# A change to a kernel

A Trainium2 kernel in raw Bass. Each change is traced through the code before it is run; then its result is given, and at the end why.

## The inputs

From the reference program:

~~~python
D_MODEL = 1024
BATCH = 1
SEQ = 1024
DEPTH = 1
D_MIX = D_MODEL
HY_WIDTH = D_MIX // 4
LRU_WIDTH = D_MIX // 4
MLA_HEADS = 8
MLA_V_DIM = (D_MIX - HY_WIDTH - LRU_WIDTH) // MLA_HEADS
MLA_NOPE_DIM = MLA_V_DIM
MLA_ROPE_DIM = MLA_V_DIM // 2
MLA_KV_LORA = 4 * MLA_V_DIM
MLA_Q_LORA = 12 * MLA_V_DIM
ROPE_THETA = 10000.0
Q_BLOCK = 128
HY_ORDER = 2
HY_SHORT_CONV = 3
HY_POS_EMB = 33
HY_FILTER_FFN = 64
HY_FAST_DECAY = 0.3
HY_SLOW_DECAY = 1.5
HY_DECAY_TARGET = 1e-2
LRU_BLOCKS = 4
LRU_BLOCK_WIDTH = LRU_WIDTH // LRU_BLOCKS
LRU_CONV = 4
LRU_C = 8.0
N_EXPERTS = 16
EC_CAPACITY_FACTOR = 2
EXPERT_FF = D_MODEL
EPS = 1e-5
IN_SIZES = [(HY_ORDER + 1) * HY_WIDTH, LRU_WIDTH, LRU_WIDTH, MLA_Q_LORA, MLA_KV_LORA, MLA_ROPE_DIM]
N_IN = sum(IN_SIZES)
IN_SPLITS = [int(v) for v in np.cumsum(IN_SIZES)[:-1]]
kernel_name = "hybrid_hyena_rglru_mla_ecmoe_encoder"
F32 = jnp.float32
~~~

The reference program's inputs, by name, type and shape:

~~~text
x: float32 [1, 1024, 1024]
ln_in_g: float32 [1024]
ln_in_b: float32 [1024]
w_in: float32 [1, 1024, 2336]
hy_conv_w: float32 [1, 3, 768]
hy_conv_b: float32 [1, 768]
hy_ffn_w1: float32 [1, 33, 64]
hy_ffn_b1: float32 [1, 64]
hy_sin_f1: float32 [1, 64]
hy_ffn_w2: float32 [1, 64, 64]
hy_ffn_b2: float32 [1, 64]
hy_sin_f2: float32 [1, 64]
hy_ffn_w3: float32 [1, 64, 1024]
hy_skip: float32 [1, 2, 256]
lru_conv_w: float32 [1, 4, 256]
lru_conv_b: float32 [1, 256]
lru_wa: float32 [1, 2, 4, 64, 64]
lru_ba: float32 [1, 2, 256]
lru_wx: float32 [1, 2, 4, 64, 64]
lru_bx: float32 [1, 2, 256]
lru_lambda: float32 [1, 2, 256]
mla_q_norm_g: float32 [1, 768]
mla_w_uq: float32 [1, 768, 768]
mla_kv_norm_g: float32 [1, 256]
mla_w_ukv: float32 [1, 256, 1024]
group_norm_g: float32 [1, 1024]
w_out: float32 [1, 1024, 1024]
ln_mix_g: float32 [1, 1024]
ln_mix_b: float32 [1, 1024]
router_w: float32 [1, 1024, 16]
exp_w_gate: float32 [1, 16, 1024, 1024]
exp_w_up: float32 [1, 16, 1024, 1024]
exp_w_down: float32 [1, 16, 1024, 1024]
ln_ffn_g: float32 [1, 1024]
ln_ffn_b: float32 [1, 1024]
~~~

## The kernel

This version passes the check below. Parts that the changes do not touch are left out, as marked.

~~~python
import numpy as np
import concourse.bass as bass
from concourse import mybir
from contextlib import ExitStack
F32 = mybir.dt.float32
F32R = mybir.dt.float32r
U32 = mybir.dt.uint32
ALU = mybir.AluOpType
ACT = mybir.ActivationFunctionType
AX = mybir.AxisListType
P = 128
D = 1024
T = 1024
# ... lines 14 to 22 left out
NE, CAP = 16, 2 * T // 16
# ... lines 24 to 27 left out
SCALE = float(DQ) ** -0.5
# ... lines 29 to 41 left out
    both = np.tile(np.concatenate([np.eye(DR), rot[0:DR, 0:DR]], axis=1), (P // DR, 1))
# ... lines 43 to 70 left out
def encoder(nc, A, out):
    ctx = ExitStack()
    with ctx:
# ... lines 74 to 77 left out
        psum = ctx.enter_context(nc.psum_tensor("psum", [P, 8 * HALF], F32))
# ... lines 79 to 98 left out
        def bank(b, n=1, p0=0, p1=P):
# ... lines 100 to 124 left out
        idxf_t, gate_t = mem(728, NE), mem(744, NE)
        idx_t = mem(760, NE).bitcast(U32)
        idx_e = mem(704, 4).bitcast(U32)
        gate_e = mem(778, 2)
# ... lines 129 to 205 left out
        best, idxs = mem(10192, 4, CAP, p1=NE2), mem(10704, CAP, p1=NE2).bitcast(U32)
# ... lines 207 to 252 left out
        s_topk, s_idxp, s_idxc = sem("topk_done"), sem("idx_turned"), sem("idx_ready")
        s_wc, s_wcu = [sem(f"expert_w_ld{c}") for c in range(WC)], sem("expert_w_used")
        s_ie, s_xe = sem("expert_idx"), [sem(f"xe_gathered{i}") for i in range(2)]
# ... lines 256 to 268 left out
            def link(ins):
                count[0] += 1
                ins.then_inc(chain, 1)
                eng.wait_ge(chain, count[0])
# ... lines 273 to 488 left out
        def _(pool):
            link = links(pool, s_pool)
            pool.memset(eps, EPS).then_inc(s_eps, 1)
            for nt in range(8):
# ... lines 493 to 497 left out
                pool.tensor_tensor(hf[:, nt, 1, :], fwd, bwd, ALU.subtract).then_inc(s_hab, 1)
# ... lines 499 to 509 left out
            def head_low(h, part):
                pool.wait_ge(s_qkh, 2 * h + 3 + part)
                if part == 0:
                    _, lo, hi = qs[h % 2]
                    pool.tensor_tensor(lo[0:DQ, :], q_at[h // 4][:, h % 4, :], hi[0:DQ, :], ALU.subtract).then_inc(s_qkp, 1)
                else:
                    _, lo, hi = ks[h % 2]
                    pool.tensor_tensor(lo[0:DV, :], k_at[h // 4][:, h % 4, :], hi[0:DV, :], ALU.subtract).then_inc(s_qkp, 1)
# ... lines 518 to 525 left out
                    pool.wait_ge(s_pa, adds_done(n) - 1)
                total = p_pair[q % 2]
                pool.tensor_tensor(total, p_at[:, (n - 1) % 4, :] if opening else total, p_at[:, n % 4, :], ALU.add).then_inc(s_pa, 1)
            OPENS = [sum(SETS[:m]) for m in range(N_SET)]
            for h in range(NH):
                for n in range(TT * h, TT * h + TT):
                    if n % TT not in OPENS and n + 1 < N_UNIT:
                        add_probs(n)
                    if n == 3:
                        head_low(1, 0)
                        head_low(1, 1)
                    if h and h + 1 < NH and n % TT in (1, 3):
                        head_low(h + 1, n % TT // 2)
                    if n in WOUT_AT:
                        k = WOUT_AT.index(n)
                        _, lo, hi = wout[k]
                        pool.wait_ge(s_woh, k + 1)
                        w = wout_in[:, k % 2, :]
                        pool.wait_ge(s_qkp, min(2 * h + 1 + (n % TT >= 3), 2 * NH - 2))
                        pool.tensor_tensor(lo, w, hi, ALU.subtract).then_inc(s_wol, 1)
                    if n in GROUPS_AT:
                        m = GROUPS_AT.index(n)
                        g, c = divmod(m, 2)
                        pool.wait_ge(s_yh, m + 1)
                        pool.tensor_tensor(y_lo[g][:, c, :], (yT_hy, hs)[g][:, c, :], y_hi32[g][:, c, :], ALU.subtract).then_inc(s_yl, 1)
            def heads_out_low(i):
                pool.wait_ge(s_oh, i + 1)
                if i >= 2:
                    pool.wait_ge(s_mix, i - 1)
                pool.tensor_tensor(ya_lo[:, i % 2], yT_at[:, :, P * i:P * i + P], ya_hi32[:, i % 2], ALU.subtract).then_inc(s_ol, 1)
            def add_heads_squares(i):
                pool.wait_ge(s_sq, SUMS + i + 1)
                o = o_sq[:, i % 2]
                link(pool.tensor_tensor(o[:, 0:2], o[:, 0:2], o[:, 2:4], ALU.add))
                pool.tensor_tensor(o[:, 0], o[:, 0], o[:, 1], ALU.add).then_inc(s_sqa, 1)
            def residual(i):
                res = xres[:, i % 2, :]
                pool.wait_ge(s_xh[i % 2], 32 + 16 * (i // 2 + 1))
                link(pool.tensor_tensor(res, res, gin, ALU.mult))
                pool.tensor_tensor(res, res, bin_, ALU.add).then_inc(s_res, 1)
            pool.wait_ge(s_qro, 2)
            pool.memset(rw, 0.0).then_inc(s_zero, 1)
            pool.wait_ge(s_gb, 32)
            residual(0)
            heads_out_low(0)
            heads_out_low(1)
            residual(1)
            add_heads_squares(1)
            for i in range(2, TT):
                residual(i)
                heads_out_low(i)
                add_heads_squares(i)
            def gather_first(e):
                pool.indirect_dma_start(xe[:, e, :], None, x1_dram,
                                        bass.IndirectOffsetOnAxis(ap=idx_t[:, e:e + 1], axis=0)).then_inc(s_xe[e], 16)
            def gather(e, n):
                copied, col = 2 * e + 2, slice(e, e + 1) if isinstance(e, int) else bass.ds(e, 1)
                pool.tensor_copy(idx_e[:, n:n + 1], idx_t[:, col]).then_inc(s_ie, 1)
                pool.tensor_copy(gate_e[:, n % 2:n % 2 + 1], gate_t[:, col]).then_inc(s_ie, 1)
                pool.wait_ge(s_ie, copied)
                if not isinstance(e, int):
                    pool.tensor_tensor(idle[:, 0:1], eps, eps, ALU.add)
                pool.indirect_dma_start(xe[:, n % 2, :], None, x1_dram,
                                        bass.IndirectOffsetOnAxis(ap=idx_e[:, n:n + 1], axis=0)).then_inc(s_xe[n % 2], 16)
            def finish(e, n, more):
                pool.wait_ge(s_yea, e + 1)
                pool.wait_ge(s_yev, e + 1)
                if more:
                    gather(e + 2, (n + 2) % 4)
                if not (isinstance(e, int) and e == 0):
                    pool.wait_ge(s_sc, 16 * e)
                if not isinstance(e, int):
                    pool.tensor_tensor(idle[:, 1:2], eps, eps, ALU.add)
                pool.indirect_dma_start(acc_dram, bass.IndirectOffsetOnAxis(ap=idx_e[:, n:n + 1], axis=0),
                                        ye[:, n % 2, :], None, compute_op=ALU.add).then_inc(s_sc, 16)
            for c in range(WS):
                _, lo, hi = wsplit[c]
                pool.wait_ge(s_whi, c + 1)
                pool.tensor_tensor(flat(lo), wraw[:, c], flat(hi), ALU.subtract).then_inc(s_wlo, 1)
            for i in range(2):
# ... lines 606 to 615 stand in the diff
            with pool.Fori(0, (NE - 4) // 4) as group:
                for i in range(2, 6):
                    finish(4 * group + i, i % 4, True)
            finish(NE - 2, (NE - 2) % 4, False)
            pool.wait_ge(s_gff, 16 * 12 + 48)
            for i in range(TT):
                pool.wait_ge(s_fn, i + 1)
                pool.tensor_tensor(fin[:, i, :], fin[:, i, :], bff, ALU.add).then_inc(s_fo, 1)
        @block.scalar
        def _(act):
            link = links(act, s_act)
            a = act.activation
            def sines(layer):
                for j in range(2):
                    act.wait_ge(s_arg, 2 * layer + j + 1)
                    h = slice(HALF * j, HALF * j + HALF)
                    a((h1, h2)[layer][:, h], warg[:, h], ACT.Sin).then_inc(s_sin, 1)
            def in_root(i):
                act.wait_ge(s_st, i + 1)
                a(sd[:, i % 2:i % 2 + 1], mv[:, i % 2, 1:2], ACT.Sqrt, bias=eps).then_inc(s_sd, 1)
            def x_copy(p, k):
                if k == 0:
                    act.wait_ge(s_xp, 2 * p + 2)
                a(xT[:, k, 256 * p:256 * p + 256], bank(turn_bank(p) + k // 2)[:, 256 * (k % 2):256 * (k % 2) + 256], ACT.Identity,
                  scale=par[:, C_LG + k:C_LG + k + 1], bias=par[:, C_LB + k:C_LB + k + 1]).then_inc(s_xT, 1)
            act.wait_ge(s_eps, 1)
            in_root(0)
            in_root(1)
            act.wait_ge(s_parc, 1)
            for p in range(TT // 2):
                for half in range(2):
                    if 2 * p + 2 + half < TT:
                        in_root(2 * p + 2 + half)
                    for k in range(4 * half, 4 * half + 4):
                        x_copy(p, k)
            def hy_copy(m):
                act.wait_ge(s_ut, 2 * m + 1)
                a(g_hy[:, m // 2, :, 0, P * (m % 2):P * (m % 2) + P],
                  bank(hy_bank(m)).rearrange("p (i c) -> p i c", i=4), ACT.Copy).then_inc(s_uta, 1)
            def hy_centre(m):
                act.wait_ge(s_pj, m + 1)
                if m >= 2:
                    act.wait_ge(s_ut, 2 * m - 2)
                y = bank(proj_bank(m), 2)
                for dst, src in ((u_hy[:, m % 2, 0:HALF], y[:, HALF:]), (reverse(m, 0, HALF), y[:, 0:HALF])):
                    ins = a(dst, src, ACT.Identity, scale=par[:, C_HYW + 6 + m:C_HYW + 7 + m], bias=par[:, C_HYB + m:C_HYB + m + 1])
                ins.then_inc(s_pja, 1)
            hy_centre(0)
            hy_centre(1)
            sines(0)
            hy_copy(0)
            sines(1)
            hy_centre(2)
            hy_copy(1)
            hy_centre(3)
            hy_copy(2)
            hy_centre(4)
            hy_copy(3)
            hy_copy(4)
            hy_centre(5)
            hy_copy(5)
            for jt in range(4):
                act.wait_ge(s_dft, jt + 1)
                if jt:
                    act.wait_ge(s_kf, 4 * jt)
                a(fodd[:, 0, :], bank(spectra_bank(jt) + 1), ACT.Copy).then_inc(s_fodd, 1)
                a(fodd[:, 1, :], bank(spectra_bank(jt) + 3), ACT.Copy).then_inc(s_fodd, 1)
            def x_high(k):
                a(x_hi[k][0], xT[:, k, :], ACT.Copy).then_inc(s_xhi, 1)
            def w_high(i):
                c = chunk_of(i)
                act.wait_ge(*LOADED[c])
                if i >= I_KV:
                    act.wait_ge(s_pj, W_HIGH_FREE[i - I_KV])
                a(w_hi[i - I_LG][0], split_low(i)[1], ACT.Copy).then_inc(s_ph, 1)
            def odd_copies(o):
                for i in range(4):
                    act.wait_ge(s_inv, 4 * o + i + 1)
                    if i or o:
                        act.wait_ge(s_z, 4 * o + i)
# ... lines 696 to 886 left out
                act.wait_ge(s_ssq, ROWS + i + 1)
                a(asd[:, i:i + 1], bank(7)[:, i:i + 1], ACT.Sqrt, scale=1.0 / (NH * DV), bias=eps).then_inc(s_rsd, 1)
            heads_out(0)
            heads_out(1)
            def router_exp(i):
                act.wait_ge(s_rm, i + 1)
                a(aff[:, i % 4, 32 * (i // 4):32 * (i // 4) + NE], bank(6)[:, NE * (i % 2):NE * (i % 2) + NE], ACT.Exp, bias=rmx[:, i % 2:i % 2 + 1],
                  accum_out=rsm[:, i % 2:i % 2 + 1]).then_inc(s_re, 1)
            def x1_copy(i):
                act.wait_ge(s_x1p, 2 * i + 1)
                if i >= 2:
                    act.wait_ge(s_lg, i - 1)
                a(x1T[i % 2][:, 0:HALF], bank(4), ACT.Copy).then_inc(s_x1ta, 1)
            def logit_copy(i):
                act.wait_ge(s_lp, i + 1)
                if i >= 2:
                    act.wait_ge(s_lg, i - 1)
                a(lg_part[:, i % 2, :], bank(7)[:, P + P * (i % 2):2 * P + P * (i % 2)], ACT.Copy).then_inc(s_lc, 1)
            def mix_root(i):
                act.wait_ge(s_st, TT + i + 1)
                a(sd[:, i % 2:i % 2 + 1], mv[:, i % 2, 1:2], ACT.Sqrt, bias=eps).then_inc(s_sd, 1)
            def acc_start(i):
                act.wait_ge(s_x1, x1_count(i))
                if i >= 2:
                    act.wait_ge(s_acst[i % 2], 16 * (i // 2))
                a(accb[:, i % 2, :], x1t[:, i % 2, :], ACT.Copy, scale=ALPHA).then_inc(s_acc, 1)
                act.wait_ge(s_acc, i + 1)
                act.dma_start(acc_tok[:, i, :], accb[:, i % 2, :]).then_inc(s_acst[i % 2], 16)
            for i in range(TT):
                heads_root(i)
                if i >= 2:
                    router_exp(i - 2)
                if i:
                    x1_copy(i - 1)
                    logit_copy(i - 1)
                if i + 2 < TT:
                    heads_out(i + 2)
                mix_root(i)
                if i + 1 < TT:
                    acc_start(i)
            router_exp(TT - 2)
            x1_copy(TT - 1)
            router_exp(TT - 1)
            acc_start(TT - 1)
            def high(e, c):
                act.wait_ge(s_wc[c], 16 * e + 16)
                if not (isinstance(e, int) and WC * e + c < WS):
                    act.wait_ge(s_wcu, WC * e + (c + 1 - WS))
                a(flat(wsplit[c % WS][0]), wraw[:, c], ACT.Copy).then_inc(s_whi, 1)
            def turned(dst, b, bank_, event, n, done):
                act.wait_ge(event, n)
                a(flat(dst[0])[:, HALF * b:HALF * b + HALF], bank(bank_), ACT.Copy).then_inc(done, 1)
            def expert(e, slot, first, last):
                for c in range(WC):
                    ahead = c + WS - 1
                    if (ahead < WC or not last) and not (first and slot == 0 and ahead < WS):
                        high(e + ahead // WC, ahead % WC)
                    if c in (1, 5):
                        act.wait_ge(s_wcu, WC * e + (c + 1))
                        a(sil[:, c // 4, :], bank(c // 2), ACT.Silu).then_inc(s_sil, 1)
                    if c in (5, 8):
                        turned(hidT, c // 8, 4, s_ht, 2 * e + c // 8 + 1, s_hta)
                    if c in (7, 9) and not last:
                        turned(xeT, c // 9, 5, s_xep, 2 * e + 2 + c // 9 + 1, s_xea)
                    if c >= 10 and last:
                        act.wait_ge(s_wcu, WC * e + (c + 1))
                        cols = slice(HALF * (c - 10), HALF * (c - 10) + HALF)
                        a(yef[0][:, cols], bank(c - 4), ACT.Copy, scale=gate_e[:, slot:slot + 1]).then_inc(s_yea, 1)
                    elif c == 10:
                        act.wait_ge(s_wcu, WC * e + 11)
                        if not first:
                            act.wait_ge(s_sc, 16 * e - 16)
                        a(ye[:, slot, 0:HALF], bank(6), ACT.Copy, scale=gate_e[:, slot:slot + 1]).then_inc(s_yea, 1)
            for i in range(2):
                act.wait_ge(s_x1st[i], 16 * TT // 2)
            act.wait_ge(s_lg, TT)
            act.wait_ge(s_mixu, TT)
            act.wait_ge(s_x1, TT + 1)
            for c in range(WS):
                high(0, c)
            act.wait_ge(s_idxc, 1)
            for b in range(2):
                turned(xeT, b, 4 + b, s_xep, b + 1, s_xea)
            expert(0, 0, True, False)
            expert(1, 1, True, False)
            with act.Fori(2, NE - 2, 2) as e:
                expert(e, 0, False, False)
                expert(e + 1, 1, False, False)
            expert(NE - 2, 0, False, False)
            expert(NE - 1, 1, False, True)
            for i in range(TT):
                act.wait_ge(s_st, 2 * TT + i + 1)
                a(sd[:, i % 2:i % 2 + 1], mv[:, i % 2, 1:2], ACT.Sqrt, bias=eps).then_inc(s_sd, 1)
                act.wait_ge(s_fi, i + 1)
                act.wait_ge(s_fg, i + 1)
                a(fin[:, i, :], fin[:, i, :], ACT.Copy, scale=fin_rstd[:, i:i + 1]).then_inc(s_fn, 1)
        @block.tensor
        def _(pe):
            mm = pe.matmul
            def x_turn(i):
                pe.wait_ge(s_xn, i + 1)
                if i == 2:
                    pe.wait_ge(s_parc, 2)
                if i in (4, 6):
                    pe.wait_ge(s_xT, (8, 24)[i // 6])
                for k in range(KT):
                    c0 = 256 * (k % 2) + P * (i % 2)
                    ins = pe.transpose(bank(turn_bank(i // 2) + k // 2)[:, c0:c0 + P], xr_in[:, i, P * k:P * k + P], ident)
                ins.then_inc(s_xp, 1)
            pe.wait_ge(s_tab, 16)
            x_turn(0)
            pe.wait_ge(s_par, 16 * 16)
            pe.transpose(bank(0)[:, 0:N_PAR], prow, ident[0:N_PAR, 0:N_PAR]).then_inc(s_parT, 1)
            pe.transpose(bank(1, p1=FFN)[:, 0:4], frow, ident[0:4, 0:4]).then_inc(s_parT, 1)
            for i in range(1, TT // 2):
                x_turn(i)
            def project_half(i, j):
                c = chunk_of(i)
                at = PROJ[i][0] - CHUNKS[c][0]
                pe.wait_ge(*LOADED[c])
                for k in range(KT):
                    if i == 0:
                        pe.wait_ge(s_xT, 8 + max(k + 1, 2) + 16 * j)
                    ins = mm(bank(proj_bank(i) + j), win_w[c][:, k, at:at + P], xT[:, k, HALF * j:HALF * j + HALF], start=(k == 0), stop=(k == KT - 1))
                return ins
            project_half(0, 0)
            x_turn(4)
            x_turn(5)
            project_half(1, 0)
            x_turn(6)
            x_turn(7)
            project_half(0, 1).then_inc(s_pj, 1)
            pe.wait_ge(s_tab, 16 * 6)
            for j in range(2):
                mm(bank(6 + j, p1=FFN), w1, pos_t[:, HALF * j:HALF * j + HALF], start=True, stop=True).then_inc(s_fmm, 1)
            project_half(1, 1).then_inc(s_pj, 1)
            def taps_filter(nt):
                if nt == 0:
                    pe.wait_ge(s_sin, 4)
                else:
                    pe.wait_ge(s_hw, nt)
                for d in range(2):
                    ins = mm(bank(6 + d), h2[:, P * nt:P * nt + P], w3[:, HALF * d:HALF * d + HALF], start=True, stop=True)
                ins.then_inc(s_f3, 1)
            def spectra(jt):
                if jt >= 2:
                    pe.wait_ge(s_kf, 4 * (jt - 1))
                for b, mat, part in ((2, fs, 1), (3, fs, 1), (0, fc, 0), (1, fc, 0)):
                    pe.wait_ge(s_hab, 4 + 4 * (b % 2))
                    if jt == 0 and b < 2:
                        pe.wait_ge((s_uta, s_utv)[b], N_HY - 1)
                    if jt == 1 and b < 2:
                        pe.wait_ge((s_uta, s_utv)[b], N_HY)
                    for n in range(4):
                        nt = 4 * (b % 2) + n
                        ins = mm(bank(spectra_bank(jt) + b), mat[:, nt, P * jt:P * jt + P], hf[:, nt, part, :], start=(n == 0), stop=(n == 3))
                    if jt == 0 and b == 0:
                        hy_turn(N_HY - 1)
                ins.then_inc(s_dft, 1)
            def project(i, k0=0, k1=KT):
                c = chunk_of(i)
                c0, w = PROJ[i]
                at = c0 - CHUNKS[c][0]
                before = proj_before(i)
                if k0 == 0:
                    pe.wait_ge(*LOADED[c])
# ... lines 1053 to 1418 left out
            def mix_half(b0, j, k, high, low, first, last):
                out_, cols = bank(b0 + j), slice(HALF * j, HALF * j + HALF)
                mm(out_, high, wout[k][0][:, cols], start=first, stop=False)
                mm(out_, high, wout[k][1][:, cols], start=False, stop=False)
                return mm(out_, low, wout[k][0][:, cols], start=False, stop=last)
            def mix(b0, k, high, low, first, last):
                mix_half(b0, 0, k, high, low, first, last)
                return mix_half(b0, 1, k, high, low, first, last)
# ... lines 1427 to 1476 left out
            pe.wait_ge(s_topk, 1)
            for i in range(4):
                ins = pe.transpose(bank(4)[:, NE2 * i:NE2 * i + NE2], best[:, i, :], ident[0:NE2, 0:NE2])
# ... lines 1480 to 1493 left out
            def expert(e, slot, last):
                zero = isinstance(e, int) and e == 0
                for c in range(WC):
# ... lines 1497 to 1510 left out
                    first, last_k = k0 == 0, k0 + 3
# ... lines 1512 to 1527 left out
            pe.wait_ge(s_idxc, 1)
# ... lines 1529 to 1537 left out
            pe.wait_ge(s_topk, 2)
# ... lines 1539 to 1553 left out
        def _(v):
            link = links(v, s_dve)
            stt, tt, ts = v.scalar_tensor_tensor, v.tensor_tensor, v.tensor_scalar
            def sine_args(layer):
                for j in range(2):
                    w, n = warg[:, HALF * j:HALF * j + HALF], turns[:, HALF * j:HALF * j + HALF]
                    v.wait_ge(s_fmm, 2 * layer + j + 1)
                    link(ts(w, bank(6 + j, p1=FFN), fpar[:, 2 * layer:2 * layer + 1], fpar[:, 2 * layer + 1:2 * layer + 2], ALU.add, ALU.mult))
                    link(ts(n, w, 1.0 / (2.0 * np.pi), MAGIC, ALU.mult, ALU.add))
                    link(ts(n, n, MAGIC, None, ALU.subtract))
                    link(stt(w, n, -TWO_PI_HI, w, ALU.mult, ALU.add))
                    link(stt(w, n, -TWO_PI_LO, w, ALU.mult, ALU.add))
                    ts(w, w, PI_IN, -PI_IN, ALU.min, ALU.max).then_inc(s_arg, 1)
# ... lines 1567 to 1570 left out
            def norm_rows(x, root, inv, mv_):
                link(v.reciprocal(inv, root))
                return ts(x, x, mv_[:, 0:1], inv, ALU.subtract, ALU.mult)
# ... lines 1574 to 1637 left out
            def fold(z):
                tt(pm[:, 0], z[:, :, 0, :], z[:, :, 1, :], ALU.add)
                tt(pm[:, 1], z[:, :, 0, :], z[:, :, 1, :], ALU.subtract).then_inc(s_fold, 1)
# ... lines 1641 to 1643 left out
            for jt in range(4):
                b0 = spectra_bank(jt)
                v.wait_ge(s_fodd, 2 * jt + 2)
                for part in range(2):
                    even, oddp = by_order(bank(b0 + 2 * part)), by_order(fodd[:, part, :])
                    tt(kf[:, :, jt, part, :], even, oddp, ALU.add).then_inc(s_kf, 1)
                    if part == 0:
                        tt(kf[:, :, 4 + jt, part, :], even, oddp, ALU.subtract).then_inc(s_kf, 1)
                    else:
                        tt(kf[:, :, 4 + jt, part, :], oddp, even, ALU.subtract).then_inc(s_kf, 1)
# ... lines 1654 to 1660 left out
            def conv(o, z):
                if o:
                    fold(z)
                for f in range(8):
# ... lines 1665 to 1680 left out
                    tt(y[:, 0:HYW], t1[:, 0:HYW], t2[:, 0:HYW], ALU.subtract)
# ... lines 1682 to 1684 left out
                for i in range(4):
# ... lines 1686 to 1689 left out
                    link(tt(s[:, 1, :], s[:, 1, :], odd, ALU.subtract))
# ... lines 1691 to 1697 left out
            def x_low(k):
# ... lines 1699 to 1703 left out
                tt(x_lo[k], xT[:, k, :], x_hi[k][1], ALU.subtract).then_inc(s_xlo, 1)
            def w_low(i):
                lo, raw = split_low(i)
                v.wait_ge(s_ph, PH0 + i - I_LG + 1)
                tt(lo, raw, w_hi[i - I_LG][1], ALU.subtract).then_inc(s_pl, 1)
# ... lines 1709 to 1714 left out
            for i in range(8):
                zz = zbuf[:, i // 2, i % 2, :]
                ins = ts(zz, zz, hrs[:, i:i + 1], None, ALU.mult)
# ... lines 1718 to 1724 left out
            link(ts(r_, e_, 2.0, None, ALU.add))
# ... lines 1726 to 1728 left out
            link(ts(q_, s2, 1.0 / 19, 1.0 / 17, ALU.mult, ALU.add))
            for k in (15, 13, 11, 9, 7, 5, 3, 1):
                link(tt(q_, q_, s2, ALU.mult))
                link(ts(q_, q_, 1.0 / k, None, ALU.add))
            link(tt(q_, q_, r_, ALU.mult))
            link(ts(r_, par[:, C_LAM:C_LAM + 4], -1.0, 0.0, ALU.mult, ALU.max))
            link(stt(q_, q_, 2.0, r_, ALU.mult, ALU.add))
            ts(sp8, q_, LRU_C, None, ALU.mult)
            ts(nsp8, q_, -LRU_C, None, ALU.mult).then_inc(s_spv, 1)
# ... lines 1738 to 1756 left out
            def latent(i, dst, gcol):
                v.wait_ge(*act_read(i))
                ts(dst, bank(proj_bank(i), 2), gcol, None, ALU.mult).then_inc(s_pjv, 1)
# ... lines 1760 to 1790 left out
            def heads_copy(u):
# ... lines 1792 to 1794 left out
                ts(at[0:DV, (2 * i + 1) % 4, :], bank(heads_bank(u), 2, DV, P), 1.0 if kind == "key" else SCALE, None, ALU.mult).then_inc(s_hpv, 1)
# ... lines 1796 to 1803 left out
            def head_low(h, part):
                v.wait_ge(s_qkh, 1 + part)
                if part == 0:
                    _, lo, hi = qs[h % 2]
                    tt(lo[0:DQ, :], q_at[h // 4][:, h % 4, :], hi[0:DQ, :], ALU.subtract).then_inc(s_qkl, 1)
                else:
                    _, lo, hi = ks[h % 2]
                    tt(lo[0:DV, :], k_at[h // 4][:, h % 4, :], hi[0:DV, :], ALU.subtract).then_inc(s_qkl, 1)
# ... lines 1812 to 1819 left out
            def rotary_low(slot):
                v.wait_ge(s_qkh, 3 + slot)
                _, lo, hi = ks[slot]
                tt(lo[DV:DQ, :], kr[DV:DQ, :], hi[DV:DQ, :], ALU.subtract).then_inc(s_qkl, 1)
# ... lines 1824 to 1881 left out
            o_scale(NH - 1, 0, 0, 256)
            sums_inverse(NH - 1, 2)
            sums_inverse(NH - 1, 3)
            for j, c in ((0, 1), (1, 0), (1, 1)):
                o_scale(NH - 1, j, 256 * c, 256 * c + 256)
            def router_max(i):
                b = i % 2
                v.wait_ge(s_lg, i + 1)
                v.tensor_reduce(rmx[:, b:b + 1], bank(6)[:, NE * b:NE * b + NE], AX.X, ALU.max, negate=True).then_inc(s_rm, 1)
            def router_share(i):
                b = i % 2
                v.wait_ge(s_re, i + 1)
                link(v.reciprocal(rri[:, b:b + 1], rsm[:, b:b + 1]))
                e_ = aff[:, i % 4, 32 * (i // 4):32 * (i // 4) + NE]
                ts(e_, e_, rri[:, b:b + 1], None, ALU.mult).then_inc(s_aff, 1)
            def x1_copy(i):
                v.wait_ge(s_x1p, 2 * i + 2)
                if i >= 2:
                    v.wait_ge(s_lg, i - 1)
                v.tensor_copy(x1T[i % 2][:, HALF:], bank(5)).then_inc(s_x1tv, 1)
            link(v.memset(aff, 0.0))
            for i in range(TT):
                b = i % 2
                x = x1t[:, b, :]
                v.wait_ge(s_mxa, i + 1)
                v.wait_ge(s_res, i + 1)
                if i >= 2:
                    v.wait_ge(s_x1st[b], 16 * (i // 2))
                    v.wait_ge(s_acc, i - 1)
                    v.wait_ge(s_x1p, 2 * (i - 1))
                stt(x, xres[:, b, :], ALPHA, bank(0, 2), ALU.mult, ALU.add).then_inc(s_mxau, 1)
                if i >= 2:
                    router_max(i - 2)
                if i:
                    x1_copy(i - 1)
                v.wait_ge(s_rsd, ROOTS + i + 1)
                v.reciprocal(ars[:, i:i + 1], asd[:, i:i + 1]).then_inc(s_on, 1)
                if i >= 2:
                    router_share(i - 2)
                v.wait_ge(s_on, i + 1)
                v.wait_ge(s_mxau, i + 1)
                if i + 1 < TT:
                    v.wait_ge(s_mix, i + 1)
                    stt(x, bank(2, 2), ars[:, i:i + 1], x, ALU.mult, ALU.add).then_inc(s_mixu, 1)
                    v.wait_ge(s_mixu, i + 1)
                    stats(x, st[:, b, :], mv[:, b, :]).then_inc(s_st, 1)
                    v.wait_ge(s_sd, TT + i + 1)
                    v.wait_ge(s_gb, 64)
                    link(v.reciprocal(rstd[:, b:b + 1], sd[:, b:b + 1]))
                    link(stt(x, x, mv[:, b, 0:1], gmix, ALU.subtract, ALU.mult))
                    stt(x, x, rstd[:, b:b + 1], bmix, ALU.mult, ALU.add).then_inc(s_x1, 1)
            halves = [slice(0, HALF), slice(HALF, D)]
            for j, h in enumerate(halves):
                v.wait_ge(s_mix, TT + j)
                ins = stt(x[:, h], bank(2 + j), ars[:, TT - 1:TT], x[:, h], ALU.mult, ALU.add)
                if j == 0:
                    link(ins)
                    v.bn_stats(st[:, b, 0:6], x[:, h])
                else:
                    ins.then_inc(s_mixu, 1)
                    v.wait_ge(s_mixu, TT)
                    link(v.bn_stats(st[:, b, 6:12], x[:, h]))
            v.bn_aggr(mv[:, b, :], st[:, b, :]).then_inc(s_st, 1)
            v.wait_ge(s_sd, 2 * TT)
            link(v.reciprocal(rstd[:, b:b + 1], sd[:, b:b + 1]))
            router_max(TT - 2)
            for h in halves:
                link(stt(x[:, h], x[:, h], mv[:, b, 0:1], gmix[:, h], ALU.subtract, ALU.mult))
                stt(x[:, h], x[:, h], rstd[:, b:b + 1], bmix[:, h], ALU.mult, ALU.add).then_inc(s_x1, 1)
            router_share(TT - 2)
            x1_copy(TT - 1)
            v.wait_ge(s_afT, 1)
            link(v.tensor_copy(affT[:, 0:3 * P], bank(7, p1=NE2)[:, 0:3 * P]))
            router_max(TT - 1)
            router_share(TT - 1)
            v.wait_ge(s_afT, 2)
            link(v.tensor_copy(affT[:, 3 * P:], bank(7, p1=NE2)[:, 3 * P:]))
            for r in range(CAP // 8):
                top = best[:, 0, 8 * r:8 * r + 8]
                link(v.max(top, affT))
# ... lines 1962 to 1982 stand in the diff
                tt(flat(lo), wraw[:, c], flat(hi), ALU.subtract).then_inc(s_wlo, 1)
            def turned(dst, b, bank_, high_done, n, done):
                v.wait_ge(high_done, n)
                h = slice(HALF * b, HALF * b + HALF)
                tt(flat(dst[1])[:, h], bank(bank_), flat(dst[2])[:, h], ALU.subtract).then_inc(done, 1)
            def expert(e, slot, first, last):
                for c in range(WC):
                    ahead = c + WS - 1
                    if (ahead < WC or not last) and not (first and slot == 0 and ahead < WS):
                        low(e + ahead // WC, ahead % WC)
                    if c in (3, 7):
                        f = c // 4
                        v.wait_ge(s_sil, 2 * e + f + 1)
                        v.wait_ge(s_wcu, WC * e + (c + 1))
                        tt(hid[:, HALF * f:HALF * f + HALF], sil[:, f, :], bank(c // 2), ALU.mult).then_inc(s_hid, 1)
                    if c in (5, 8):
                        turned(hidT, c // 8, 4, s_hta, 2 * e + c // 8 + 1, s_htv)
                    if c in (7, 9) and not last:
                        turned(xeT, c // 9, 5, s_xea, 2 * e + 2 + c // 9 + 1, s_xev)
                    if c == 8 and last:
                        v.wait_ge(s_gff, 16 * 12 + 48)
                        link(v.tensor_copy(idxf_t[:, 0:1], idx_t[:, NE - 1:NE]))
                        ts(picks[:, :], iota, idxf_t[:, 0:1], None, ALU.is_equal).then_inc(s_topk, 1)
                    if c >= 10 and last:
                        v.wait_ge(s_yea, NE - 1 + c - 9)
                        cols = slice(HALF * (c - 10), HALF * (c - 10) + HALF)
                        stt(yef[1][:, cols], bank(c - 4), gate_e[:, slot:slot + 1], yef[2][:, cols], ALU.mult, ALU.subtract).then_inc(s_yev, 1)
                    elif c == 11:
                        v.wait_ge(s_wcu, WC * e + WC)
                        if not first:
                            v.wait_ge(s_sc, 16 * e - 16)
                        ts(ye[:, slot, HALF:], bank(7), gate_e[:, slot:slot + 1], None, ALU.mult).then_inc(s_yev, 1)
            v.wait_ge(s_wlo, WS)
            for b in range(2):
                turned(xeT, b, 4 + b, s_xea, b + 1, s_xev)
            expert(0, 0, True, False)
            expert(1, 1, True, False)
            with v.Fori(2, NE - 2, 2) as e:
                expert(e, 0, False, False)
                expert(e + 1, 1, False, False)
            expert(NE - 2, 0, False, False)
            expert(NE - 1, 1, False, True)
            for i in range(TT):
                x, b = bank(2 * (i % 4), 2), i % 2
                v.wait_ge(s_xf, i + 1)
                stats(x, st[:, b, :], mv[:, b, :]).then_inc(s_st, 1)
                v.wait_ge(s_st, 2 * TT + i + 1)
                stt(fin[:, i, :], x, mv[:, b, 0:1], gff, ALU.subtract, ALU.mult).then_inc(s_fg, 1)
                v.wait_ge(s_sd, 2 * TT + i + 1)
                v.reciprocal(fin_rstd[:, i:i + 1], sd[:, b:b + 1]).then_inc(s_fi, 1)
_INS = ["x", "ln_in_g", "ln_in_b", "w_in", "hy_conv_w", "hy_conv_b", "hy_ffn_w1", "hy_ffn_b1", "hy_sin_f1",
        "hy_ffn_w2", "hy_ffn_b2", "hy_sin_f2", "hy_ffn_w3", "hy_skip", "lru_conv_w", "lru_conv_b", "lru_wa", "lru_ba",
        "lru_wx", "lru_bx", "lru_lambda", "mla_q_norm_g", "mla_w_uq", "mla_kv_norm_g", "mla_w_ukv", "group_norm_g",
        "w_out", "ln_mix_g", "ln_mix_b", "router_w", "exp_w_gate", "exp_w_up", "exp_w_down", "ln_ffn_g", "ln_ffn_b"]
def kernel(**inputs):
    import numpy as _np
    import concourse.bacc as _bacc
    from concourse import mybir as _mybir
    from concourse.bass_utils import run_bass_kernel_spmd as _run
    nc = _bacc.Bacc("TRN2", target_bir_lowering=False, num_devices=1)
    given = {name: _np.ascontiguousarray(inputs[name]) for name in _INS}
    given.update(shape_constants())
    arrays = {f"in_{name}": a for name, a in given.items()}
    aps = {name: nc.dram_tensor(f"in_{name}", a.shape, _mybir.dt.from_np(a.dtype), kind="ExternalInput").ap()
           for name, a in given.items()}
    out = nc.dram_tensor("out_0", (1, T, D), F32, kind="ExternalOutput").ap()
    encoder(nc, aps, out)
    r = _run(nc, [arrays], core_ids=[0])
    return r.results[0]["out_0"]
~~~

## The check

Each version is built for the chip and then run in the instruction-level simulator with its race detector on. The run must end, and the outputs must be finite and agree with the reference within bounds. A version can fail by a data race, a semaphore race, a deadlock, NaN or inf, wrong values, a read of memory that it has not written, or a refusal by the build. The simulator fills memory that was never written with NaN and refuses most reads of bytes that still belong to an earlier tile.

## Change 1, to the kernel above

~~~diff
--- before.py
+++ after.py
@@ -606,10 +606,10 @@
                 pool.wait_ge(s_x1st[i], 16 * TT // 2)
                 pool.wait_ge(s_acst[i], 16 * TT // 2)
             pool.wait_ge(s_idxc, 1)
-            pool.tensor_copy(gate_e, gate_t[:, 0:2]).then_inc(s_ie, 1)
-            pool.wait_ge(s_ie, 1)
             gather_first(0)
             gather_first(1)
+            pool.wait_ge(s_idxc, 2)
+            pool.tensor_copy(gate_e, gate_t[:, 0:2]).then_inc(s_ie, 1)
             pool.tensor_copy(idx_e[:, 0:2], idx_t[:, 0:2]).then_inc(s_ie, 3)
             finish(0, 0, True)
             finish(1, 1, True)
@@ -1962,21 +1962,19 @@
                 link(v.max_index(idxs[:, 8 * r:8 * r + 8], top, affT))
                 if r + 1 < CAP // 8:
                     link(v.match_replace(affT, top, affT, -1.0))
-            link(v.tensor_copy(best[:, 1, :], idxs))
-            for i in range(2):
-                ins = v.tensor_copy(best[:, 2 + i, ::-1], best[:, i, :])
-            ins.then_inc(s_topk, 1)
+            v.tensor_copy(best[:, 1, :], idxs)
+            v.tensor_copy(best[:, 2, ::-1], best[:, 0, :])
+            ts(best[:, 3, ::-1], idxs, float(T // 2), None, ALU.add).then_inc(s_topk, 1)
             v.wait_ge(s_idxp, 1)
             b4 = bank(4)[:, 0:4 * NE2].rearrange("p (i e) -> p i e", i=4)
             lo_a, lo_i = b4[:, 0, 0:NE], b4[:, 1, 0:NE]
             link(v.tensor_copy(pick[:, 0:2, :], b4[:, 2:4, 32:32 + NE]))
             hi_a, hi_i, first = pick[:, 0, :], pick[:, 1, :], pick[:, 2, :]
-            link(ts(hi_i, hi_i, float(T // 2), None, ALU.add))
             tt(first, lo_a, hi_a, ALU.is_ge)
-            link(tt(gate_t, lo_a, hi_a, ALU.max))
-            link(tt(hi_a, lo_i, hi_i, ALU.subtract))
-            link(tt(hi_a, hi_a, first, ALU.mult))
-            tt(idx_t, hi_a, hi_i, ALU.add).then_inc(s_idxc, 1)
+            link(tt(idxf_t, lo_i, hi_i, ALU.subtract))
+            link(tt(idxf_t, idxf_t, first, ALU.mult))
+            tt(idx_t, idxf_t, hi_i, ALU.add).then_inc(s_idxc, 1)
+            tt(gate_t, lo_a, hi_a, ALU.max).then_inc(s_idxc, 1)
             def low(e, c):
                 v.wait_ge(s_whi, WC * e + (c + 1))
                 _, lo, hi = wsplit[c % WS]
~~~

### Trace

**Step 1. The hunks.**
- Pool, line 606 on: `gate_e` copy and `pool.wait_ge(s_ie, 1)` leave the place before the gathers. `gather_first(0)` and `gather_first(1)` follow `s_idxc` 1 directly. Then `pool.wait_ge(s_idxc, 2)`, the `gate_e` copy (+1 on `s_ie`), and the `idx_e` copy (+3).
- Vector, line 1962 on: the link on the copy into `best[:, 1, :]` goes. `best[:, 3, ::-1]` is now `idxs` plus 512, written by `ts`, with the `s_topk` increment.
- Vector, after `s_idxp`: the add of 512 to `hi_i` goes. The select arithmetic moves from `hi_a` to `idxf_t`. `idx_t` raises `s_idxc` to 1, and `gate_t`, which reads `lo_a` in PSUM bank 4, moves to the end and raises `s_idxc` to 2.

**Step 2. The top-k tail.** Does dropping the link leave a read of unfinished data?
- `best[:, 1, :]` is written from `idxs`. The next copy reads `best[:, 0, :]`, and the `ts` reads `idxs`.
- Both sources were finished under `link(v.max(...))` and `link(v.max_index(...))`, the last pair being round CAP // 8 - 1 = 15.
- Nothing after the first copy reads `best[:, 1, :]` on this engine. The old third copy did, which is why it had a link.
- The one increment is on the last of three instructions of one queue. ScalarE, VectorE and GpSimdE queues are strict FIFO in the Trainium skill's "PSUM — Partial Sum Buffer", so the last one's completion stands for the other two. This closes.

**Step 3. Is the new `ts` legal, and is its value right?**
- `idxs` is uint32, [NE2, 128], and the output is float32 in SBUF. The vector unit computes in fp32, exact below 2^24, and an index plus 512 stays below 1024.
- Reversed writing puts rank 0 at column 127, as the old copy of `best[:, 1, :]` did.
- The 512 is added on every partition, but `pick[:, 0:2, :]` takes only columns 32 to 47 of slots 2 and 3. The low side reads slots 0 and 1, columns 0 to 15, which carry no offset. The values are those of the old code.

**Step 4. The select arithmetic.**
- `first = lo_a >= hi_a` has no link. It is followed by a linked subtract into `idxf_t`, so `first` is done before the multiply reads it.
- `idxf_t = lo_i - hi_i`, then times `first`, then `+ hi_i` gives `lo_i` or `hi_i`. This is right, and `hi_a` is no longer overwritten, so the later maximum sees the real affinity.
- `idxf_t` is `mem(728, NE)`, columns 728 to 743. `gate_t` is 744 to 759, `idx_t` 760 to 775, `gate_e` 778 and 779. No overlap. The only other printed use of `idxf_t` is in the last expert, on the same engine and after its own write. The subtract has one operand in PSUM and one in `pick`, as the old one did.

**Step 5. `s_idxc` as a count.** Could a wait for 1 be met by the wrong increment? `idx_t` comes first and `gate_t` second on one queue, so 1 means `idx_t` is written. `pool.wait_ge(s_idxc, 2)` is reached in any case, since the vector's last instruction waits on nothing. No hang is visible there.

**Step 6. `s_ie` as a count.** Pool adds 1 and then 3, total 4. `finish(0, 0, True)` calls `gather(2, 2)`: copied = 6, and 4 + 1 + 1 = 6. `finish(1, 1, True)` calls `gather(3, 3)`: 8 and 8. In the loop, e = 2 calls `gather(4, 0)`: 10 and 10. The last in the loop, e = 13, calls `gather(15, 3)`: copied = 32, and 4 + 2 × 14 = 32. The first scatter reads `idx_e[:, 0:1]` behind the wait for 6, so that copy is complete. The counts agree.

**Step 7. Bank 4 and the late `gate_t`.** Who may write bank 4 once `s_idxc` is 1?
- `tt(gate_t, lo_a, hi_a, ALU.max)` reads `lo_a`, which is `b4[:, 0, 0:NE]` with `b4` in `bank(4)`.
- Tensor does `pe.wait_ge(s_idxc, 1)` and then starts the expert part. Lines 1529 to 1537 are left out, but ScalarE evacuates with `turned(xeT, b, 4 + b, s_xep, b + 1, s_xea)`, reading `bank(4)` for b = 0. So the first transposes of `xe` go to bank 4.
- Those transposes depend on `s_xe[0]`, whose gather is now issued after `pool.wait_ge(s_idxc, 1)` alone.
- In the old order every read of bank 4 by the vector engine was issued at or before the instruction that raised `s_idxc` to 1. Now the read by `gate_t` comes after it. No printed wait for `s_idxc` 2 exists outside Pool, and Pool's comes after both gathers are issued.
- The vector read of bank 4 and the tensor write of bank 4 are therefore unordered. About 2 µs of DMA usually lies between them, but a delay is not an order. The Trainium skill's "PSUM — Partial Sum Buffer" asks for a semaphore guard by bank × quadrant.

**Step 8. `gate_e` and its first readers.** What orders the copy before ScalarE's use?
- Expert 0, c = 10: `act.wait_ge(s_wcu, WC * e + 11)`, then `a(ye[:, slot, 0:HALF], bank(6), ACT.Copy, scale=gate_e[:, slot:slot + 1])`. VectorE at c = 11 waits for `s_wcu` at WC and reads the same column. Neither waits for `s_ie`.
- Formerly the chain was: `gate_e` copy, `pool.wait_ge(s_ie, 1)`, gather, `s_xe[0]`, transposes, `s_wcu`. The order was carried by the gather.
- Now the gathers of experts 0 and 1 are issued before the copy. By c = 10 of expert 0 the tensor engine has needed at most `xe` 0 and `xe` 1, both issued earlier. The next gather, `gather(2, 2)`, sits behind `s_yea` 1, which this very read raises.
- So no printed edge leads from the write of `gate_e` to its readers in expert 0. For expert 1 the wait `s_sc` is skipped too, because `first` is True. Its next-expert turns at c = 7 do need `xe` of expert 2, which comes after the wait for `s_ie` 6, so expert 1 is ordered that way.
- Only a wait for `s_ie` in the left-out lines could save expert 0.

**Step 9. Other removed order.** `gather_first` reads `idx_t` behind `s_idxc` 1, which is correct. Later writes of `gate_e` by `gather(e + 2, ...)` follow `s_yea` and `s_yev` at e + 1, so they come after the readers.

**Step 10. Weighing.** Values, counts and operand rules hold, and in the simulator's timing the numbers would likely be right. At least two accesses have lost their order: `gate_e` between Pool and ScalarE or VectorE in expert 0, and bank 4 between VectorE and TensorE. The bank 4 pair is met first in time. Both are the kind a race detector reports, so a data race is expected, with the left-out lines as the only reservation.

Verdict before the run: it fails with a data race (chance of passing: 10 in 100).

### Result

The version failed with a data race.

~~~text
PsumBankConflict: PSUM bank conflict (core 0): PE WRITE(psum) and the earlier DVE READ(psum) both use PSUM bank 4, partitions 0-31, and nothing orders them: the earlier instruction is DVE instruction #657 and engine PE is only synchronized with DVE instructions through #656.
Prior Instruction I-7909 : DVE TensorTensor out=[dt.float32@arena_49_set+744:[[53200, 128], [1, 16]]] in=[dt.float32@psum_set+2048:[[4096, 128], [1, 16]], dt.float32@arena_49_set+10832:[[53200, 128], [1, 16]]] op=AluOpType.max  update:S[idx_ready]++1
Current Instruction I-5341 :  PE Matmult wait:S[xe_gathered0]>=16 out=[dt.float32@psum_set+2048:[[4096, 128], [1, 128]]] in=[dt.float32@arena_49_set:[[53200, 128], [1, 128]], dt.float32@arena_49_set+976:[[53200, 128], [1, 128]]] start_tensor_calc=True stop_tensor_calc=True is_transpose=True tile_size=(128, 128) tile_position=(0, 0) 
~~~

## Trying a fix

Step 7 found this fault: DVE #657 is the `gate_t` maximum, the PE write is the first `xe` transpose, and `s_idxc` 1 covers only #656. Tensor needs `s_idxc` 2. Its added wait for `s_ie` 4 also restores step 8's lost `gate_e` order for expert 0.

~~~diff
--- before.py
+++ after.py
@@ -1526,5 +1526,6 @@
                         pe.wait_ge(s_xev, 2 * e + 3)
                         xe_turn(e + 1, 1 - slot, 1, 5)
-            pe.wait_ge(s_idxc, 1)
+            pe.wait_ge(s_idxc, 2)
+            pe.wait_ge(s_ie, 4)
             xe_turn(0, 0, 0, 4)
             xe_turn(0, 0, 1, 5)
~~~

Count 2 puts the `gate_t` read before the bank 4 transposes. Count 4 carries both Pool copies through `s_wcu` to the gate readers. Neither Pool copy waits for Tensor work issued behind these added waits, so no cycle is visible, and `gather(2, 2)` raises `s_ie` only after expert 0. The remaining risk is a left-out user of `s_idxc` 1 that reuses the memory of `pick`, or an earlier bank 4 write in hidden lines. A pass is likely. Chance of passing: 83 in 100.

The patched version passed the check.

The run confirms that the bank 4 race is gone and that the counts 2 and 4 end without a hang; the patched version was not run on a chip. It cures the fault and keeps the early gathers. It gives up any overlap of the first `xe` transposes with Pool's two copies. Count 1 of `s_ie` would cover `gate_e`, so the `idx_e` copy is extra order. Pool makes both copies behind its own wait for `s_idxc` 2, so the wait for `s_ie` 4 also puts the `gate_t` read before the transposes. No run tested either added line alone.

## Why change 1 failed

The rule that decides the case is a semaphore guard by bank × quadrant, from the Trainium skill's "PSUM — Partial Sum Buffer". Before the change the maximum was linked ahead of the instruction that raised `s_idxc`, so one count covered both bank reads and the write of `idx_t`.

That page says simultaneous access raises `PSUM_COLLISION`. Whether a chip would meet it is unclear, not run: a 16-column read would have to outlast the gather, a DMA whose time step 7 puts at about 2 µs.

The trace in hindsight. The verdict before the run was right, and step 7 decided it. The message's wait and output settle what that step inferred across left-out tensor lines. Recounting `s_ie` (4, 6, 8, 10, 32), round 15 and columns 728 to 779 confirms steps 2, 4 and 6.

Step 8 named a second fault, `gate_e` read in expert 0 with no printed order after its write. No run showed it alone, so it is likely but not proven, and it rests on hidden tensor lines. The patched version guards it with `pe.wait_ge(s_ie, 4)`, whose order reaches the readers through `s_wcu`, likely raised in those lines.

To carry over. When a signal is moved to an earlier instruction of a queue, list every access left behind it and check whether the work that the signal releases conflicts with it: over the same bytes in SBUF, or over the same bank × quadrant in PSUM. When a copy is moved behind a DMA that used to carry its order, find a new wait that orders each reader of that copy.
